# Opening loads of a double-buffered interleave kernel: how the first x and y tiles are split over the two issuing queues, with the semaphores that go with them

A Trainium2 kernel in Tile, reviewed for correctness before it was run.

## The reference

~~~python
import numpy as np
def setup_inputs():
    batch, seq, dim = 32, 256, 1024
    return {
        "x": np.random.randn(batch, seq, dim).astype(np.float32),
        "y": np.random.randn(batch, seq, dim).astype(np.float32),
    }
def reference(x: np.ndarray, y: np.ndarray) -> np.ndarray:
    batch, seq, dim = x.shape
    result = np.zeros((batch, seq, dim * 2), dtype=np.float32)
    result[..., 0::2] = x
    result[..., 1::2] = y
    return result.astype(np.float32)
import numpy as _np_drawn
_drawn = setup_inputs
def setup_inputs():
    _np_drawn.random.seed(255864058)
    return _drawn()
~~~

## The kernel before

This version passed the check below.

~~~python
import concourse.bass as bass
import concourse.tile as tile
from concourse import mybir
def _interleave(nc, x, y, out):
    P = 128
    W = 8192
    H = W // 2
    total = 1
    for s in x.shape:
        total *= s
    n = total // (P * W)
    assert n * P * W == total
    def rows(ap, names, k):
        flat = ap.rearrange("b s d -> (b s d)")
        return flat[k * names : (k + 1) * names].rearrange("(p w) -> p w", p=P)
    fp32 = mybir.dt.float32
    xt = [nc.alloc_sbuf_tensor(f"xt{b}", [P, W], fp32).ap() for b in (0, 1)]
    yt = [nc.alloc_sbuf_tensor(f"yt{b}", [P, W], fp32).ap() for b in (0, 1)]
    ot = [nc.alloc_sbuf_tensor(f"ot{b}", [P, W], fp32).ap() for b in (0, 1)]
    xsem = [nc.alloc_semaphore(f"xsem{b}") for b in (0, 1)]
    hsem = nc.alloc_semaphore("hsem")
    ysem = [nc.alloc_semaphore(f"ysem{b}") for b in (0, 1)]
    woven = nc.alloc_semaphore("woven")
    osem = [nc.alloc_semaphore(f"osem{b}") for b in (0, 1)]
    xs = [rows(x, P * W, k) for k in range(n)]
    ys = [rows(y, P * W, k) for k in range(n)]
    os_ = [rows(out, 2 * P * W, k) for k in range(n)]
    nc.sync.dma_start(out=xt[0][:, :H], in_=xs[0][:, :H]).then_inc(xsem[0], 16)
    nc.scalar.dma_start(out=xt[0][:, H:], in_=xs[0][:, H:]).then_inc(hsem, 16)
    for k in range(n):
        b = k % 2
        if k >= 2:
            nc.sync.wait_ge(woven, 4 * (k - 2) + 3)
        if k:
            nc.sync.dma_start(out=xt[b], in_=xs[k]).then_inc(xsem[b], 16)
        if k >= 2:
            nc.sync.wait_ge(woven, 4 * (k - 2) + 4)
        nc.sync.dma_start(out=yt[b], in_=ys[k]).then_inc(ysem[b], 16)
    for k in range(n):
        b = k % 2
        for h in (0, 1):
            c = slice(h * H, (h + 1) * H)
            if h == 0:
                nc.vector.wait_ge(xsem[b], 16 * (k // 2 + 1))
            elif k == 0:
                nc.vector.wait_ge(hsem, 16)
            if k:
                nc.vector.wait_ge(osem[h], 16 * k)
            nc.vector.tensor_copy(out=ot[h][:, 0::2], in_=xt[b][:, c]).then_inc(woven, 1)
            if h == 0:
                nc.vector.wait_ge(ysem[b], 16 * (k // 2 + 1))
            nc.vector.tensor_copy(out=ot[h][:, 1::2], in_=yt[b][:, c]).then_inc(woven, 1)
    for k in range(n):
        for h in (0, 1):
            nc.scalar.wait_ge(woven, 4 * k + 2 * h + 2)
            nc.scalar.dma_start(
                out=os_[k][:, h * W : (h + 1) * W], in_=ot[h]
            ).then_inc(osem[h], 16)
    nc.scalar.wait_ge(osem[0], 16 * n)
    used = sorted(s.num for s in [*xsem, hsem, *ysem, woven, osem[0]])
    assert used == list(range(used[0], used[-1] + 1)), used
    nc.scalar.sem_clear(range(used[0], used[-1] + 1))
    nc.scalar.nop(nofuse=True).wait_op(osem[1], 16 * n, "sem-ge").then_inc(
        osem[1], -16 * n
    )
def kernel_body(tc, x, y, out):
    nc = tc.nc
    tc.close()
    tc.compile()
    _interleave(nc, x, y, out)
    blocks = nc.main_func.blocks
    for engine in (mybir.EngineType.SP, mybir.EngineType.Activation):
        opening = blocks[0].instructions
        at, moved = next(
            (b, i)
            for b in blocks[1:]
            for i in b.instructions
            if i.engine == engine and i.opcode == "DMACopy"
        )
        assert not (moved.sync_info and moved.sync_info.on_wait)
        body = at.instructions
        body.remove(moved)
        gate = next(
            n
            for n, i in enumerate(opening)
            if i.engine == engine and i.opcode == "Drain"
        )
        opening.insert(gate, moved)
        at.instructions = body
        blocks[0].instructions = opening
_INS = ['x', 'y']
_OUTS = [((32, 256, 2048), 'float32')]
def kernel(**inputs):
    import numpy as _np
    import concourse.bacc as _bacc
    import concourse.tile as _tile
    from concourse import mybir as _mybir
    from concourse.bass_utils import run_bass_kernel_spmd as _run
    nc = _bacc.Bacc("TRN2", target_bir_lowering=False, num_devices=1)
    arrays, args = {}, []
    for name in _INS:
        a = _np.ascontiguousarray(inputs[name])
        if a.dtype.kind in "iu":
            a = a.astype(_np.int64)
        arrays[f"in_{name}_dram"] = a
        args.append(nc.dram_tensor(f"in_{name}_dram", a.shape, _mybir.dt.from_np(a.dtype), kind="ExternalInput").ap())
    for i, (shape, dtype) in enumerate(_OUTS):
        dt = _mybir.dt.from_np(_np.dtype(dtype))
        args.append(nc.dram_tensor(f"out_{i}_dram", shape, dt, kind="ExternalOutput").ap())
    with _tile.TileContext(nc) as tc:
        kernel_body(tc, *args)
    r = _run(nc, [arrays], core_ids=[0])
    got = tuple(r.results[0][f"out_{i}_dram"] for i in range(len(_OUTS)))
    return got[0]
~~~

## The change

The kernel interleaves x and y element by element: whole tiles are loaded, each half is woven with two strided VectorE copies, and the woven halves are stored. Previously the first x tile was split between the SP and Activation queues, and the first y tile followed on SP. Now SP opens with the whole first x tile and Activation with the whole first y tile, so both loads start in the preamble. The extra semaphore for the second half of x is then no longer needed and is removed.

~~~diff
--- before.py
+++ after.py
@@ -17,34 +17,32 @@
     xt = [nc.alloc_sbuf_tensor(f"xt{b}", [P, W], fp32).ap() for b in (0, 1)]
     yt = [nc.alloc_sbuf_tensor(f"yt{b}", [P, W], fp32).ap() for b in (0, 1)]
     ot = [nc.alloc_sbuf_tensor(f"ot{b}", [P, W], fp32).ap() for b in (0, 1)]
     xsem = [nc.alloc_semaphore(f"xsem{b}") for b in (0, 1)]
-    hsem = nc.alloc_semaphore("hsem")
     ysem = [nc.alloc_semaphore(f"ysem{b}") for b in (0, 1)]
     woven = nc.alloc_semaphore("woven")
     osem = [nc.alloc_semaphore(f"osem{b}") for b in (0, 1)]
     xs = [rows(x, P * W, k) for k in range(n)]
     ys = [rows(y, P * W, k) for k in range(n)]
     os_ = [rows(out, 2 * P * W, k) for k in range(n)]
-    nc.sync.dma_start(out=xt[0][:, :H], in_=xs[0][:, :H]).then_inc(xsem[0], 16)
-    nc.scalar.dma_start(out=xt[0][:, H:], in_=xs[0][:, H:]).then_inc(hsem, 16)
+    nc.sync.dma_start(out=xt[0], in_=xs[0]).then_inc(xsem[0], 16)
+    nc.scalar.dma_start(out=yt[0], in_=ys[0]).then_inc(ysem[0], 16)
     for k in range(n):
         b = k % 2
         if k >= 2:
             nc.sync.wait_ge(woven, 4 * (k - 2) + 3)
         if k:
             nc.sync.dma_start(out=xt[b], in_=xs[k]).then_inc(xsem[b], 16)
         if k >= 2:
             nc.sync.wait_ge(woven, 4 * (k - 2) + 4)
-        nc.sync.dma_start(out=yt[b], in_=ys[k]).then_inc(ysem[b], 16)
+        if k:
+            nc.sync.dma_start(out=yt[b], in_=ys[k]).then_inc(ysem[b], 16)
     for k in range(n):
         b = k % 2
         for h in (0, 1):
             c = slice(h * H, (h + 1) * H)
             if h == 0:
                 nc.vector.wait_ge(xsem[b], 16 * (k // 2 + 1))
-            elif k == 0:
-                nc.vector.wait_ge(hsem, 16)
             if k:
                 nc.vector.wait_ge(osem[h], 16 * k)
             nc.vector.tensor_copy(out=ot[h][:, 0::2], in_=xt[b][:, c]).then_inc(woven, 1)
             if h == 0:
@@ -56,9 +54,9 @@
             nc.scalar.dma_start(
                 out=os_[k][:, h * W : (h + 1) * W], in_=ot[h]
             ).then_inc(osem[h], 16)
     nc.scalar.wait_ge(osem[0], 16 * n)
-    used = sorted(s.num for s in [*xsem, hsem, *ysem, woven, osem[0]])
+    used = sorted(s.num for s in [*xsem, *ysem, woven, osem[0]])
     assert used == list(range(used[0], used[-1] + 1)), used
     nc.scalar.sem_clear(range(used[0], used[-1] + 1))
     nc.scalar.nop(nofuse=True).wait_op(osem[1], 16 * n, "sem-ge").then_inc(
         osem[1], -16 * n
~~~

## The check

The check is the build for the chip, then a run in the instruction-level simulator with its race detector on. The run must end, and the outputs must be finite and agree with the reference within bounds. The ways it can end:

A. it passes
B. a data race: two accesses to the same memory (SBUF, PSUM or DRAM) that nothing orders, a PSUM bank conflict among them
C. a semaphore race: a wait that different increments can meet, or an increment or clear that is not ordered with a wait and can change what the wait sees
D. deadlock or hang: instructions wait on each other for ever, whether the build finds the cycle, the simulator stops, or the run times out
E. NaN or inf turns up in an output or on the way
F. wrong values: finite, but they differ from the reference by more than the check allows
G. a read of memory that was never written or still holds another tile's data, or an access out of bounds
H. the build refuses the kernel: no space, an operand or instruction that the hardware rules do not allow, or a check of the builder such as low-precision accumulation
I. the chip stops the program with an error

## The review, before the run

Sizes: the total is 8,388,608 elements and `P * W` is 1,048,576, so `n` is 8. Six tensors of 32 KiB per partition make 192 KiB, as before, within the roughly 208 KiB usable.

**`ysem[0]` (least trusted).** Its increments now come from two queues. The opening load is issued by `nc.scalar`, and the loads for k=2, 4, 6 by `nc.sync`. A DMA semaphore shared by two transfers in flight would let a wait pass on mixed increments, as the Trainium skill's "DMA: Bandwidth & Descriptors" warns.

Here the k=2 load of `yt[0]` follows `nc.sync.wait_ge(woven, 4 * (k - 2) + 4)`, that is `woven >= 4`. VectorE's fourth increment comes after it passed `ysem[0] >= 16` at k=0, so the Activation load has fully landed before SP issues the next one. Only one DMA is ever in flight on `ysem[0]`. The thresholds 16, 32, 48, 64 for k=0, 2, 4, 6 match one load each. The skipped k=0 load under `if k:` is replaced exactly once, so there is neither a missing nor a double increment.

**`xsem[0]`.** The opening SP load gives 16, and k=2, 4, 6 bring it to 64. The waits are `16 * (k // 2 + 1)`. The reload at k=2 follows `woven >= 3`, after both x copies of k=0.

**Removed `hsem` wait.** At k=0, h=1 VectorE reads `xt[0][:, H:]` with no wait of its own. The whole tile is now one DMA, whose full 16 was awaited at h=0. Every later trip already relied on this. No use of `hsem` remains.

**`xt`, `yt` reuse.** Trip k adds four to `woven` in the order x0, y0, x1, y1. Thresholds `4(k-2)+3` and `4(k-2)+4` are the last x copy and the last y copy of trip k-2. The two writers of `yt[0]`, Activation and then SP, are ordered through `ysem[0]`, VectorE and `woven`.

**`ot` and stores.** Unchanged. VectorE waits `osem[h] >= 16 * k` before overwriting, and Activation waits `4 * k + 2 * h + 2` before storing. At k=0 nothing is pending on `ot`.

**Semaphore numbers and clear.** Allocation order is now `xsem0, xsem1, ysem0, ysem1, woven, osem0, osem1`. The first six should stay consecutive, so the `used` assertion holds, and `osem[1]` lies outside the cleared range. With sequential numbering `ysem[0]` takes the number `hsem` had, which was already incremented by a preamble DMA.

Before the clear, Activation has passed `woven >= 32`, so all VectorE waits are over. SP's last wait, `woven >= 24`, precedes its k=7 load of `yt[1]`, which VectorE awaited. All loads have therefore landed. `osem[0] >= 128` covers the stores on that semaphore, and the final nop waits `osem[1] >= 128` and subtracts 128.

**Moved instructions.** The first `DMACopy` of SP is the `xt[0]` load and the first of Activation is the `yt[0]` load. Both are emitted before any wait on their engine, so the `on_wait` assertion holds. Each writes its own buffer and reads only an input, so leaving the barrier behind exposes nothing new.

**Deadlock.** The k=0 and k=1 loads need no `woven`. From then on SP at k waits only on VectorE at k-2, and VectorE at k waits on stores of k-1. No cycle exists.

**Shapes and numerics.** The opening loads use the same `[128, 8192]` patterns as every other load. `ot[h][:, 0::2]` and `xt[b][:, c]` are both 4096 wide. Partition p of `os_[k]` holds 2W elements, matching W pairs from x and y. The copies are fp32 to fp32, and every element of `ot` is written before a store. PSUM is not used.

Chances: A 93%, B 1.5%, C 2.5%, D 1%, E 0.2%, F 0.5%, G 0.3%, H 0.8%, I 0.2%.

Forecast: A

## The result

The version passed the check. It also gave the right result on a Trainium2 chip.

## Which parts matter

Each of these was run through the same check:

- the change without its part at lines 38 to 38 (from `nc.sync.dma_start(out=yt[b], in_=ys[k]).then_inc(ysem[b], 16)`) of the kernel before: failed with a data race ("RaceCondition: Single-core race (core 0) / WRITE(yt0) without proper synchronization with prior op WRITE(yt0) that updates ysem0 to 16, but this WRITE only waited on ysem0 >= 0. Both are SDMA packets (numbered per (queue, engine) ring, over the whole run, in the order their producers registered them): prior is packets on HWDGE queue of Activation (qActDynamicHW) engines 0,1,2,3,4,5,6,7,8,9,10,11,12,13,14,15 (#0 on engine 0); current is packets on HWDGE queue of SP (qSPDynamicHW) engines 0,1,2,3,4,5,6,7,8,9,10,11,12,13,14,15 (#1 on engine 0): different DM")

## Why

The riskiest place is `yt[0]` with `ysem[0]`. After the change both have two issuing queues. Activation issues the opening load, `nc.scalar.dma_start(out=yt[0], in_=ys[0]).then_inc(ysem[0], 16)`, and SP issues every later one.

What keeps the two writers apart is first of all the new guard `if k:` in front of SP's y load. It leaves exactly one load of `yt[0]` for k=0.

The next write of `yt[0]` is SP's load at k=2, behind `nc.sync.wait_ge(woven, 4 * (k - 2) + 4)`, which is `woven >= 4`. VectorE reaches four only after the second y copy of k=0. That copy follows `nc.vector.wait_ge(ysem[b], 16 * (k // 2 + 1))` with value 16. So Activation's load has landed and both halves have been read before SP overwrites the buffer.

The same chain keeps one transfer at a time on `ysem[0]`, so 16, 32, 48 and 64 each stand for one complete load.

The run with the guard left out decides this point. SP then loads `yt[0]` at k=0 as well. The race detector reported two writes of `yt0`: the prior one on Activation's queue, the current one on SP's, which "only waited on ysem0 >= 0". The current packets are "#1 on engine 0" of SP's ring. That fits the code: SP's #0 is the `xt[0]` load, and its second load would be this y load.

Both copies carry the same bytes from `ys[0]`, but the two writes are still unordered. By counting, `ysem[0]` would also gain 16 too many. The k=0 wait could then be met by a mixture of the two loads, and the k=2 wait for 32 could pass before the k=2 load had landed. These later effects were not reported; the tool message names the double write.

The removal of `hsem` holds because x's first tile is now one transfer. VectorE's `xsem[0] >= 16` at h=0 covers the columns read at h=1, as on every later trip. Had the load stayed split, with the first y load on SP as before, while the `hsem` wait went, the second half would have been read with nothing to order it (not run).

The semaphore bookkeeping holds because the allocation and the list `[*xsem, *ysem, woven, osem[0]]` were shortened together. Keeping the allocation but dropping it from the list would leave a gap if numbers are handed out in sequence. The `assert used == list(...)` would then stop the build (not run).

At the end Activation has passed `woven >= 32`, and VectorE adds the last of those 32 increments only after all its own waits. SP's last wait is for 24, and its k=7 y load after it must land before VectorE can finish. So no wait is pending on a cleared semaphore, and every load increment has arrived.

The two instructions moved into the opening block are SP's `xt[0]` load and Activation's `yt[0]` load. Neither has a wait, and they write different buffers.

The evidence does not isolate the `hsem` removal, the shortened list or the move to the opening block: only one left-out part is shown. It also gives no timing, so whether the new split is faster is not settled.

## On a chip

This version did give the right result on a Trainium2 chip, but one right result does not by itself prove the ordering. That rests on the code: Activation's load of `yt[0]` is ordered before SP's reload by `ysem[0]` and `woven`. Nothing shown says how often the program was executed, so the end-of-kernel clearing of semaphores that repeated runs would rely on rests on reading the code.

## The review in hindsight

The review was right, and the deciding step was the one under `ysem[0]`. It named the two issuing queues, then derived from `woven >= 4` that "Only one DMA is ever in flight on `ysem[0]`". It also noticed that the k=0 load under `if k:` "is replaced exactly once, so there is neither a missing nor a double increment". The run without that guard failed at this buffer, which confirms the place it trusted least.

It treated the guard mainly as a matter of counts. The failing run shows that without it the reported fault is two unordered writes to `yt[0]`. The review covers this only indirectly, in the line that the two writers "are ordered through `ysem[0]`, VectorE and `woven`". That chain begins at k=2 and would not cover a load at k=0. This is a difference of emphasis and does not affect the forecast.

## What to carry to other kernels

When a load is hoisted out of a loop to another issuing queue, check that the loop no longer issues it on that trip. The run with the guard left out failed on exactly this, with two unordered writes to one buffer. The Trainium skill's "DMA: Bandwidth & Descriptors" warns that two transfers in flight on one semaphore can satisfy a wait between them. So where two queues share a semaphore, trace the wait that makes the first transfer complete before the second is issued.
